# Rescheduling of the input-activation, context and rotary-table loads behind the first weight tiles

A Trainium2 kernel in raw Bass, reviewed for correctness before it was run.

## The reference

~~~python
import jax
import jax.numpy as jnp
from jax import lax
import numpy as np
D_MODEL = 2048
BATCH = 1
SEQ = 256
DEPTH = 1
GRID_W = 64
CTX_LEN = 256
HEAD_DIM = 128
N_Q_HEADS = 16
N_KV_HEADS = 4
Q_PER_KV = N_Q_HEADS // N_KV_HEADS
ATTN_WIDTH = N_Q_HEADS * HEAD_DIM
KV_WIDTH = N_KV_HEADS * HEAD_DIM
N_FOURIER_GROUPS = 4
FOURIER_GROUP_DIM = 256
FOURIER_WIDTH = N_FOURIER_GROUPS * FOURIER_GROUP_DIM
N_BRANCHES = 2
Q_END = ATTN_WIDTH
K_END = Q_END + KV_WIDTH
V_END = K_END + KV_WIDTH
F_END = V_END + FOURIER_WIDTH
IN_WIDTH = F_END + N_BRANCHES * D_MODEL
D_FF = 4 * D_MODEL
N_MOD = 6
Q_BLOCK = 128
ROPE_THETA = 10000.0
ROPE_AXIS_PAIRS = HEAD_DIM // 4
EPS = 1e-6
kernel_name = 'hybrid_gqa_fnet_adaln_prefix_block'
def rmsnorm(x, g):
    xf = x.astype(jnp.float32)
    xf = xf * lax.rsqrt(jnp.mean(xf * xf, axis=-1, keepdims=True) + EPS)
    return (xf * g.astype(jnp.float32)).astype(x.dtype)
def modulate(h, shift, scale):
    return h * (1 + scale) + shift
def axial_rope_tables(rows):
    inv = 1.0 / (ROPE_THETA ** (jnp.arange(ROPE_AXIS_PAIRS, dtype=jnp.float32) / ROPE_AXIS_PAIRS))
    row_ang = jnp.arange(rows, dtype=jnp.float32)[:, None] * inv
    col_ang = jnp.arange(GRID_W, dtype=jnp.float32)[:, None] * inv
    ang = jnp.concatenate([
        jnp.broadcast_to(row_ang[:, None, :], (rows, GRID_W, ROPE_AXIS_PAIRS)),
        jnp.broadcast_to(col_ang[None, :, :], (rows, GRID_W, ROPE_AXIS_PAIRS))], axis=-1)
    ang = ang.reshape(rows * GRID_W, 2 * ROPE_AXIS_PAIRS)
    return jnp.cos(ang), jnp.sin(ang)
def apply_rope(x, cos, sin):
    xf = x.astype(jnp.float32).reshape(x.shape[:-1] + (HEAD_DIM // 2, 2))
    x1, x2 = xf[..., 0], xf[..., 1]
    c = cos[None, :, None, :]
    s = sin[None, :, None, :]
    out = jnp.stack([x1 * c - x2 * s, x1 * s + x2 * c], axis=-1)
    return out.reshape(x.shape).astype(x.dtype)
def heads(t, n_heads):
    return t.reshape(t.shape[0], t.shape[1], n_heads, HEAD_DIM)
def block_attention(q, k, v):
    b, n = q.shape[0], q.shape[1]
    nblk = n // Q_BLOCK
    qb = q.reshape(b, nblk, Q_BLOCK, N_KV_HEADS, Q_PER_KV, HEAD_DIM).transpose(1, 0, 2, 3, 4, 5)
    scale = HEAD_DIM ** -0.5
    def one_block(q_blk):
        s = jnp.einsum('bqhgd,bkhd->bhgqk', q_blk, k).astype(jnp.float32) * scale
        p = jax.nn.softmax(s, axis=-1).astype(v.dtype)
        return jnp.einsum('bhgqk,bkhd->bqhgd', p, v)
    o = lax.map(one_block, qb)
    return o.transpose(1, 0, 2, 3, 4, 5).reshape(b, n, ATTN_WIDTH)
def fourier_mix(u):
    b, n = u.shape[0], u.shape[1]
    ug = u.astype(jnp.float32).reshape(b, n, N_FOURIER_GROUPS, FOURIER_GROUP_DIM)
    f = jnp.fft.fft2(ug, axes=(1, 3), norm='ortho').real
    return f.reshape(b, n, FOURIER_WIDTH).astype(u.dtype)
def merge_branches(attn_o, four_in, gate_logits, w_attn_o, w_fourier, w_out):
    a = attn_o @ w_attn_o
    f = fourier_mix(four_in) @ w_fourier
    g_a, g_f = jnp.split(gate_logits, N_BRANCHES, axis=-1)
    return (jax.nn.sigmoid(g_a) * a + jax.nn.sigmoid(g_f) * f) @ w_out
def sq_relu_mlp(h, w1, w2):
    return jnp.square(jax.nn.relu(h @ w1)) @ w2
def setup_inputs(seed: int = 0) -> dict:
    key = jax.random.key(seed)
    ks = jax.random.split(key, 17)
    def nrm(k, shape, scale):
        return jax.random.normal(k, shape, dtype=jnp.float32) * scale
    return {
        'x': nrm(ks[0], (BATCH, SEQ, D_MODEL), 1.0),
        'c': nrm(ks[1], (BATCH, D_MODEL), 1.0),
        'ctx': nrm(ks[2], (BATCH, CTX_LEN, D_MODEL), 1.0),
        'c_ctx': nrm(ks[3], (D_MODEL,), 1.0),
        'w_ada': nrm(ks[4], (DEPTH, D_MODEL, N_MOD * D_MODEL), 0.5 * D_MODEL ** -0.5),
        'b_ada': nrm(ks[5], (DEPTH, N_MOD * D_MODEL), 0.02),
        'norm1_g': 1.0 + nrm(ks[6], (DEPTH, D_MODEL), 0.02),
        'w_in': nrm(ks[7], (DEPTH, D_MODEL, IN_WIDTH), D_MODEL ** -0.5),
        'q_norm_g': 1.0 + nrm(ks[8], (DEPTH, HEAD_DIM), 0.02),
        'k_norm_g': 1.0 + nrm(ks[9], (DEPTH, HEAD_DIM), 0.02),
        'w_attn_o': nrm(ks[10], (DEPTH, ATTN_WIDTH, D_MODEL), ATTN_WIDTH ** -0.5),
        'w_fourier': nrm(ks[11], (DEPTH, FOURIER_WIDTH, D_MODEL), FOURIER_WIDTH ** -0.5),
        'w_out': nrm(ks[12], (DEPTH, D_MODEL, D_MODEL), D_MODEL ** -0.5),
        'norm2_g': 1.0 + nrm(ks[13], (DEPTH, D_MODEL), 0.02),
        'w1': nrm(ks[14], (DEPTH, D_MODEL, D_FF), D_MODEL ** -0.5),
        'w2': nrm(ks[15], (DEPTH, D_FF, D_MODEL), D_FF ** -0.5),
        'final_norm_g': 1.0 + nrm(ks[16], (D_MODEL,), 0.02),
    }
def reference(x, c, ctx, c_ctx, w_ada, b_ada, norm1_g, w_in, q_norm_g, k_norm_g,
              w_attn_o, w_fourier, w_out, norm2_g, w1, w2, final_norm_g):
    n_lat = x.shape[1]
    ROWS = n_lat // GRID_W
    cos, sin = axial_rope_tables(ROWS)
    xc = ctx
    for l in range(DEPTH):
        need_ctx_out = l < DEPTH - 1
        w_in_l = w_in[l]
        mod = jax.nn.silu(c) @ w_ada[l] + b_ada[l]
        mod_c = jax.nn.silu(c_ctx) @ w_ada[l] + b_ada[l]
        sh1, sc1, g1, sh2, sc2, g2 = jnp.split(mod[:, None, :], N_MOD, axis=-1)
        csh1, csc1, cg1, csh2, csc2, cg2 = jnp.split(mod_c, N_MOD, axis=-1)
        h = modulate(rmsnorm(x, norm1_g[l]), sh1, sc1)
        hc = modulate(rmsnorm(xc, norm1_g[l]), csh1, csc1)
        p = h @ w_in_l
        q = apply_rope(rmsnorm(heads(p[..., :Q_END], N_Q_HEADS), q_norm_g[l]), cos, sin)
        k = apply_rope(rmsnorm(heads(p[..., Q_END:K_END], N_KV_HEADS), k_norm_g[l]), cos, sin)
        v = heads(p[..., K_END:V_END], N_KV_HEADS)
        kc = rmsnorm(heads(hc @ w_in_l[:, Q_END:K_END], N_KV_HEADS), k_norm_g[l])
        vc = heads(hc @ w_in_l[:, K_END:V_END], N_KV_HEADS)
        k_all = jnp.concatenate([k, kc], axis=1)
        v_all = jnp.concatenate([v, vc], axis=1)
        o = block_attention(q, k_all, v_all)
        y = merge_branches(o, p[..., V_END:F_END], p[..., F_END:], w_attn_o[l], w_fourier[l], w_out[l])
        if need_ctx_out:
            qc = rmsnorm(heads(hc @ w_in_l[:, :Q_END], N_Q_HEADS), q_norm_g[l])
            pcr = hc @ w_in_l[:, V_END:]
            oc = block_attention(qc, kc, vc)
            yc = merge_branches(oc, pcr[..., :FOURIER_WIDTH], pcr[..., FOURIER_WIDTH:],
                                w_attn_o[l], w_fourier[l], w_out[l])
            xc = xc + cg1 * yc
            hc2 = modulate(rmsnorm(xc, norm2_g[l]), csh2, csc2)
            xc = xc + cg2 * sq_relu_mlp(hc2, w1[l], w2[l])
        x = x + g1 * y
        h2 = modulate(rmsnorm(x, norm2_g[l]), sh2, sc2)
        x = x + g2 * sq_relu_mlp(h2, w1[l], w2[l])
    return rmsnorm(x, final_norm_g)
_drawn_inputs = setup_inputs
def setup_inputs(seed=0):
    import zlib
    import numpy as np
    out = dict(_drawn_inputs(seed))
    spreads = {}
    factors = {'ctx': 6.324,
     'norm1_g': 8.0,
     'q_norm_g': 8.0,
     'k_norm_g': 8.0,
     'norm2_g': 5.904,
     'final_norm_g': 2.914}
    for name, (base, spread) in spreads.items():
        noise = np.random.default_rng([zlib.crc32(name.encode()), seed]).standard_normal(out[name].shape)
        drawn = base * np.exp(spread * noise) if base else spread * noise
        out[name] = jnp.asarray(drawn.astype(out[name].dtype))
    for name, factor in factors.items():
        out[name] = (out[name] * factor).astype(out[name].dtype)
    return out
~~~

## The kernel before

This version passed the check below.

Parts that the change does not touch are left out, as marked.

~~~python
from contextlib import ExitStack
import numpy as np
import concourse.bass as bass
from concourse import mybir
F32 = mybir.dt.float32
F32R = mybir.dt.float32r
ALU = mybir.AluOpType
ACT = mybir.ActivationFunctionType
AX = mybir.AxisListType
P = 128
D = 2048
T = 256
TB = T // P
KT = D // P
HD = 128
NH = 16
NKV = 4
QPK = NH // NKV
DFF = 4 * D
FW = 1024
FG = 256
NC = 1024
HC = 512
EPS = 1e-6
SCALE = HD ** -0.5
K0, V0, FO0, GA0, GF0 = 2048, 2560, 3072, 4096, 6144
RAW = 8
SPL = 4
AHEAD = 2
CHUNKS = [("K", 8), ("V", 8), ("F", 16), ("Q0", 16), ("Q1", 16), ("GA0", 16), ("GA1", 16),
          ("GF0", 16), ("GF1", 16), ("A0", 16), ("B0", 8), ("A1", 16), ("B1", 8), ("O0", 16), ("O1", 16)]
CI = {name: i for i, (name, _) in enumerate(CHUNKS)}
MODS = ["S0", "C0", "S1", "C1"]
MOD_BANKS = {"S0": (0, 1), "C0": (2, 3), "S1": (4, 7), "C1": (4, 7)}
K_AMONG = {("S1", 9): 1, ("S1", 15): 1}
TILES, _k = [], 0
for _name in MODS:
    for _n in range(KT):
        TILES.append((_name, _n))
        for _ in range(K_AMONG.get((_name, _n), 0)):
            TILES.append(("K", _k))
            _k += 1
MODS_END = len(TILES)
for _name, _n in CHUNKS:
    TILES += [(_name, k) for k in range(_k if _name == "K" else 0, _n)]
LAST = {name: m for m, (name, _) in enumerate(TILES)}
FIRST = {name: TILES.index((name, 0)) for name in LAST}
M1 = len(TILES)
N1 = DFF // NC
M2 = M1 + N1 * KT
N2 = DFF // P * (D // NC)
CI1 = len(CHUNKS)
ADA_COLS = [6, 7, 8, 9, 4, 5, 10, 11]
STREAM = []
ADA_AT = {}
ADA_END = {}
_units, _n = 0.0, 0
for _m, (_name, _k) in enumerate(TILES):
    STREAM.append(("M", _m, 0))
    _units += 0.0 if _m < MODS_END + 2 else 2.0 if _name in "KV" else 1.0
    ADA_AT[_m] = []
    while _n < 128 and _n < _units * 0.62:
        ADA_AT[_m].append(_n)
        STREAM.append(("A", _n // KT, _n % KT))
        if _n % KT == KT - 1:
            ADA_END[_m] = _n // KT
        _n += 1
assert _n == 128
S1 = len(STREAM)
STREAM_AT = {("M", m): i for i, (kind, m, _) in enumerate(STREAM) if kind == "M"}
SQX = {8 + 2 * n: n for n in range(4)}
XN = {16 + n: n for n in range(4)}
TAB_K = 21
MOD_COLS = {LAST[name] + (2 if p < 3 else 1): p for p, name in enumerate(MODS)}
XTR = {22 + 2 * n: (("x", "c")[n % 2], n // 2) for n in range(16)}
K_TILES = dict(CHUNKS)["K"]
K_AT = [TILES.index(("K", k)) for k in range(K_TILES)]
MODULATE = {K_AT[0] - 4: 0, K_AT[1] - 4: 1, K_AT[1] + 1: 2, K_AT[1] + 4: 3} | {K_AT[k]: k for k in range(4, K_TILES)}
FOUR1 = {FIRST["Q0"] + 1 + d: d for d in range(8)}
FOUR2 = {FIRST["Q0"] + 9 + g: g for g in range(4)}
KTR = {FIRST["V"] + 6 + t: t for t in range(4)}
ROPE_Q = {FIRST[f"Q{c}"] + 17 + g: (c, g) for c in range(2) for g in range(4)}
QTR = {FIRST[f"Q{c}"] + 19 + g: (c, g) for c in range(2) for g in range(4)}
UNITS = NH * TB
SLOT0 = FIRST["Q1"] + 8
SLOTS = {SLOT0 + 2 * u: u for u in range(UNITS + 3)}
OH = {SLOT0 + 2 * UNITS + 1 + g: g for g in range(4)}
OL = {SLOT0 + 2 * (UNITS + 2) + g: g for g in range(4)}
MTR = {FIRST["B0"] + 10 + g: (0, g) for g in range(4)} | {FIRST["O0"] + 1 + g: (1, g) for g in range(4)}
XS_NOW = 3
G1_LOAD, G2_LOAD, X_LOAD = FIRST["Q0"] + 24, FIRST["A0"] + 4, FIRST["A1"] + 20
ADA_SUM = {m + 1: jc for m, jc in ADA_END.items()}
ADA_SUM = {min(m, M1 - 1): jc for m, jc in ADA_SUM.items()}
MISC = [("vec", 0)]
for _m in range(M1):
    if _m in MOD_COLS:
        MISC.append(("mod", MOD_COLS[_m]))
    if _m in XTR:
        MISC.append(XTR[_m])
    if _m in ADA_SUM:
        MISC += [("ada", ADA_SUM[_m], h) for h in range(1 if ADA_SUM[_m] < 4 else 2)]
    if _m in KTR:
        MISC.append(("k", KTR[_m]))
    if _m in FOUR1:
        MISC.append(("four1", FOUR1[_m]))
    if _m in FOUR2:
        MISC.append(("four2", FOUR2[_m]))
    if _m in QTR:
        MISC.append(("q", QTR[_m]))
    if _m in MTR:
        MISC.append(("m", MTR[_m]))
MISC += [("xs", g) for g in range(8)]
MISC_AT, _uses = {}, {4: 0, 5: 0, 6: 0, 7: 0}
_busy_from = next(i for i, k in enumerate(MISC) if k == ("q", (0, 3))) + 1
_busy_to = next(i for i, k in enumerate(MISC) if k == ("m", (0, 0)))
_turn = 0
for _i, _key in enumerate(MISC):
    if _key[0] in ("vec", "mod", "x", "c"):
        _b = (5, 6)[_i % 2]
    elif _busy_from <= _i < _busy_to:
        _b = 5
    else:
        _b = (5, 6, 7)[_turn % 3]
        _turn += 1
    MISC_AT[_key] = (_b, _uses[_b])
    _uses[_b] += 1
HI = [("f", g) for g in range(4)] + [("o", g) for g in range(4)]
HI += [("m", k) for k in MTR.values()] + [("xs", k) for k in range(KT)]
HI_AT = {key: i + 1 for i, key in enumerate(HI)}
def block_program(nc, x, c, ctx_, c_ctx, w_ada, b_ada, norm1_g, w_in, q_norm_g, k_norm_g,
                  w_attn_o, w_fourier, w_out, norm2_g, w1, w2, final_norm_g,
                  identity, dft, rope_c, rope_s, out):
    with ExitStack() as stack:
        base = (nc.sbuf_base + 63) // 64 * 64
        where = {}
        at = base
        for region, size in [("raw", RAW * NC * 4 // 1024), ("wh", 16), ("wl", 16), ("acc", 8), ("h", 32), ("x", 16), ("c", 32),
                             ("q", 16), ("kv", 16), ("f", 16), ("p", 8), ("g1", 8)]:
            where[region] = at
            at += size * 1024
        small = [at]
        def place(name, shape, dt, region, skip=0):
            return nc.alloc_sbuf_tensor_at(name, shape, dt, offset=where[region] + skip)
        def little(name, shape, dt=F32):
            t = nc.alloc_sbuf_tensor_at(name, shape, dt, offset=small[0])
            n = 4
            for d in shape[1:]:
                n *= d
            small[0] += (n + 31) // 32 * 32
            return t
        raw = place("raw", [P, RAW, NC], F32, "raw")
        wh = place("wh", [P, SPL, NC], F32R, "wh")
        wl = place("wl", [P, SPL, NC], F32R, "wl")
        acc = place("acc", [P, 2, NC], F32, "acc")
        rows = place("rows", [P, P], F32, "acc")
        pair_sum = place("pair_sum", [4, 2], F32, "acc", 512)
        cc4 = place("cc4", [P, 4 * KT + P], F32R, "acc", 1024)
        hT = [place(f"hT{i}", [P, KT, T], F32R, "h", i * 16384) for i in range(2)]
        cT = [place(f"cT{i}", [P, KT, T], F32R, "c", i * 16384) for i in range(2)]
        oS = [place("oS0", [P, KT, T], F32R, "q"), place("oS1", [P, KT, T], F32R, "kv")]
        mT = [place(f"mT{i}", [P, KT, T], F32R, "h", i * 16384) for i in range(2)]
        h2T = [place(f"h2T{i}", [P, KT, T], F32R, "h", i * 16384) for i in range(2)]
        yT = [place(f"yT{i}", [P, FW // P, T], F32R, "f", i * 8192) for i in range(2)]
        hidS = [place(f"hidS{i}", [P, 2, 2, T], F32R, "f", 8192 + i * 4096) for i in range(2)]
        xt = place("xt", [P, TB, D], F32, "x")
        ct = place("ct", [P, TB, D], F32, "kv")
        junk_x = place("junk_x", [P, D], F32, "h")
        xhT = place("xhT", [P, KT, T], F32, "q")
        chT = place("chT", [P, KT, T], F32, "f")
# ... lines 170 to 193 left out
        dft_sb = place("dft_sb", [P, TB, 3 * FG], F32, "g1")
        ropeC = place("ropeC", [P, TB, HD], F32, "g1", TB * 3 * FG * 4)
        ropeS = place("ropeS", [P, TB, HD], F32, "g1", TB * (3 * FG + HD) * 4)
        g2row = place("g2row", [P, D], F32, "p")
        fgrow = place("fgrow", [P, D], F32, "g1")
# ... lines 199 to 211 left out
        tabS = little("tabS", [P, TB, HD])
        gq = little("gq", [P, 2, HD])
        ssx = little("ssx", [P, 4])
        ssk = little("ssk", [P, 16])
# ... lines 216 to 234 left out
        bank = [stack.enter_context(nc.psum_tensor(f"bank{i}", [P, HC], F32)) for i in range(8)]
        def sem(name):
            return stack.enter_context(nc.semaphore(name))
        vec_in = sem("vec_in")
        x_in = sem("x_in")
        ctx_in = sem("ctx_in")
        ident_in = sem("ident_in")
        dft_in = sem("dft_in")
        rope_in = sem("rope_in")
        raw_full = [sem(f"raw_full{i}") for i in range(RAW)]
        g1_in = sem("g1_in")
# ... lines 246 to 253 left out
        cc_ready = sem("cc_ready")
        cc4_hi = sem("cc4_hi")
        cc4_ready = sem("cc4_ready")
        modrow_ready = sem("modrow_ready")
        sqx_ready = sem("sqx_ready")
        rstd_ready = sem("rstd_ready")
        xn_ready = sem("xn_ready")
        gain_ready = sem("gain_ready")
        h_hi = sem("h_hi")
        h_tmp = sem("h_tmp")
        h_lo = sem("h_lo")
        wh_done = sem("wh_done")
        wl_done = sem("wl_done")
        gemm_done = sem("gemm_done")
        bank_full = sem("bank_full")
        bank_free = sem("bank_free")
        misc_full = {b: sem(f"misc_full{b}") for b in (5, 6, 7)}
        misc_free = {b: sem(f"misc_free{b}") for b in (5, 6, 7)}
        mac_step = sem("mac_step")
        g_done = sem("g_done")
        sqk_ready = sem("sqk_ready")
        sqq_ready = sem("sqq_ready")
        kn_ready = sem("kn_ready")
        qr_ready = sem("qr_ready")
        hi_done = sem("hi_done")
        s_done = sem("s_done")
        nb_ready = sem("nb_ready")
        exp_done = sem("exp_done")
        pn_ready = sem("pn_ready")
        pt_full = sem("pt_full")
        pt_ready = sem("pt_ready")
        pv_done = sem("pv_done")
        o_ready = sem("o_ready")
        ol_done = sem("ol_done")
        mid_done = sem("mid_done")
        x1_ready = sem("x1_ready")
        sq1_ready = sem("sq1_ready")
        xs_ready = sem("xs_ready")
        hT_full = sem("hT_full")
        hid_ready = sem("hid_ready")
        hs_hi = sem("hs_hi")
        hs_lo = sem("hs_lo")
        x2_ready = sem("x2_ready")
        sq2_ready = sem("sq2_ready")
        res_ready = sem("res_ready")
        block = stack.enter_context(nc.Block())
        def misc_wait_full(eng, key):
            b, n = MISC_AT[key]
            eng.wait_ge(misc_full[b], n + 1)
            return bank[b]
        def misc_wait_freed(eng, key):
            b, n = MISC_AT[key]
            eng.wait_ge(misc_free[b], n + 1)
        def wait_bank(eng, ci, last, b):
            if b < 3:
                eng.wait_ge(bank_full, 3 * ci + b + 1)
            else:
                eng.wait_ge(gemm_done, last + 1)
        @block.sync
        def _(sp):
            def slot_free(s):
                if s < RAW:
                    return
                kind, a, k = STREAM[s - RAW]
                if kind == "M":
                    sp.wait_ge(wl_done, a + 1)
                else:
                    sp.wait_ge(mac_step, a * KT + k + 1)
            def tile_source(m):
                name, k = TILES[m]
                r = slice(k * P, (k + 1) * P)
                if name in MODS:
                    chunk = "SC".index(name[0]) * 2 + int(name[1])
                    return w_ada[r, chunk * NC:(chunk + 1) * NC]
                if name in "KV":
                    col = K0 if name == "K" else V0
                    return w_in[2 * k * P:2 * (k + 1) * P, col:col + HC].rearrange("(t p) n -> p t n", p=P)
                col0 = {"F": FO0, "Q0": 0, "Q1": NC, "GA0": GA0, "GA1": GA0 + NC, "GF0": GF0, "GF1": GF0 + NC}
                if name in col0:
                    return w_in[r, col0[name]:col0[name] + NC]
                n = int(name[1])
                return {"A": w_attn_o, "B": w_fourier, "O": w_out}[name[0]][r, n * NC:(n + 1) * NC]
            for s, (kind, a, k) in enumerate(STREAM):
                if kind == "M" and a == G1_LOAD:
                    b, n = MISC_AT["four2", 3]
                    sp.wait_ge(misc_full[b], n + 1)
                    sp.dma_start(g1row[:], b_ada[2 * D:3 * D].partition_broadcast(P)).then_inc(g1_in, 16)
                if kind == "M" and a == G2_LOAD:
                    sp.wait_ge(pv_done, UNITS)
                    sp.dma_start(g2row[:], b_ada[5 * D:6 * D].partition_broadcast(P)).then_inc(g2_in, 16)
                if kind == "M" and a == X_LOAD:
                    sp.wait_ge(gemm_done, LAST["A1"] + 1)
                    sp.dma_start(x1[:], x.rearrange("(b p) n -> p b n", p=P)).then_inc(xr_in, 16)
                slot_free(s)
                if kind == "M":
                    src = tile_source(a)
                else:
                    src = w_ada[k * P:(k + 1) * P, ADA_COLS[a] * NC:(ADA_COLS[a] + 1) * NC]
                dst = raw[:, s % RAW, :]
                if kind == "M" and TILES[a][0] in "KV":
                    dst = dst.rearrange("p (t n) -> p t n", t=2)
                sp.dma_start(dst, src).then_inc(raw_full[s % RAW], 16)
            def load_w1(i, k):
                s = S1 + k
                if isinstance(i, int) and i == 0 and k < RAW:
                    slot_free(s)
                else:
                    sp.wait_ge(wl_done, i * KT + (M1 + k - RAW + 1))
                sp.dma_start(raw[:, s % RAW, :], w1[k * P:(k + 1) * P, bass.ts(i, NC)])\
                    .then_inc(raw_full[s % RAW], 16)
            for k in range(KT):
                load_w1(0, k)
            with nc.sync.Fori(1, N1) as i:
                for k in range(KT):
                    load_w1(i, k)
            with nc.sync.Fori(0, N2 // 8) as g:
                for j in range(8):
                    sp.wait_ge(wl_done, g * 8 + (M2 + j - RAW + 1))
                    sp.dma_start(raw[:, (S1 + j) % RAW, :],
                                 w2[bass.ds(g * 512 + (j // 2) * P, P), (j % 2) * NC:(j % 2 + 1) * NC])\
                        .then_inc(raw_full[(S1 + j) % RAW], 16)
            sp.wait_ge(x1_ready, 8)
            sp.dma_start(fgrow[:], final_norm_g.partition_broadcast(P)).then_inc(fg_in, 16)
            for b in range(TB):
                sp.wait_ge(res_ready, b + 1)
                sp.dma_start(out[b * P:(b + 1) * P, :], res[:, b, :]).then_inc(stored, 16)
            sp.wait_ge(stored, 16 * TB)
        @block.gpsimd
        def _(pool):
            nc.gpsimd.memset(ones[:], 1.0).then_inc(const_set, 1)
            nc.gpsimd.memset(cc4[:, 4 * KT:].bitcast(F32), 0.0).then_inc(const_set, 1)
            nc.gpsimd.memset(half_neg[:], -0.5).then_inc(const_set, 1)
            pool.wait_ge(const_set, 3)
            steps = [0]
            def then(ins):
                steps[0] += 1
                ins.then_inc(pool_step, 1)
                pool.wait_ge(pool_step, steps[0])
            def rstd(result, total, mean, width, n):
                then(nc.gpsimd.tensor_scalar(mean, total, 1.0 / width, EPS, ALU.mult, ALU.add))
                return nc.gpsimd.tensor_tensor(result, mean, half_neg[:, 0:n], ALU.pow)
            pool.wait_ge(sqx_ready, 4)
            rstd(rsx[:], ssx[:], msum[:, 0:4], D, 4).then_inc(rstd_ready, 1)
            for k in range(K_TILES):
                for vv, src in enumerate((xhT, chT)):
                    n = 2 * k + vv
                    misc_wait_freed(pool, (("x", "c")[vv], k))
                    pool.wait_ge(gain_ready, 1 if k < 4 else 2)
                    if n >= 2:
                        pool.wait_ge(h_lo, n - 1)
                    for j in range(2):
                        f = 2 * k + j
                        nc.gpsimd.tensor_scalar(hmod[:, vv, j, :], src[:, f, :], gain1[:, f, vv:vv + 1],
                                                mods[:, 0, f, vv:vv + 1], ALU.mult, ALU.add).then_inc(h_tmp, 1)
            pool.wait_ge(sqk_ready, 16)
            pool.wait_ge(rstd_ready, 1)
            rstd(rsk[:], ssk[:], msum[:], HD, 16).then_inc(rstd_ready, 1)
            for ch in range(2):
                pool.wait_ge(sqq_ready, 16 * (ch + 1))
                pool.wait_ge(rstd_ready, 2 + ch)
                then(rstd(rsq[:, ch, :], ssq[:, ch, :], msum[:], HD, 16))
                then(nc.gpsimd.tensor_scalar(qs[:, ch, :], rsq[:, ch, :], SCALE, None, ALU.mult))
                nc.gpsimd.tensor_scalar(nqs[:, ch, :], qs[:, ch, :], -1.0, None, ALU.mult).then_inc(rstd_ready, 1)
            for parts, result, seen, n in ((ss1, rs1, sq1_ready, 4), (ss2, rs2, sq2_ready, 5)):
                pool.wait_ge(seen, 8)
                pool.wait_ge(rstd_ready, n)
                then(nc.gpsimd.tensor_tensor(parts[:, :, 0:2], parts[:, :, 0:2], parts[:, :, 2:4], ALU.add))
                then(nc.gpsimd.tensor_tensor(msum2[:, 0:2], parts[:, :, 0], parts[:, :, 1], ALU.add))
                rstd(result[:], msum2[:, 0:2], msum2[:, 2:4], D, 2).then_inc(rstd_ready, 1)
        @block.scalar
        def _(act):
            act.dma_start(ident[:], identity).then_inc(ident_in, 16)
            for r in (0, 2):
                act.dma_start(pair_sum[r:r + 2, :], identity[0:2, 0:2]).then_inc(ident_in, 16)
            act.dma_start(rows[0:16, :], c.rearrange("(r n) -> r n", n=P)).then_inc(vec_in, 16)
            act.dma_start(rows[16:32, :], c_ctx.rearrange("(r n) -> r n", n=P)).then_inc(vec_in, 16)
            act.dma_start(rows[32:48, :], norm1_g.rearrange("(r n) -> r n", n=P)).then_inc(vec_in, 16)
            act.dma_start(rows[48:64, :], norm2_g.rearrange("(r n) -> r n", n=P)).then_inc(vec_in, 16)
            act.dma_start(rows[64:96, :], b_ada[0:2 * D].rearrange("(r n) -> r n", n=P)).then_inc(vec_in, 16)
            act.dma_start(rows[96:128, :], b_ada[3 * D:5 * D].rearrange("(r n) -> r n", n=P)).then_inc(vec_in, 16)
            act.dma_start(xt[:], x.rearrange("(b p) n -> p b n", p=P)).then_inc(x_in, 16)
            act.dma_start(ct[:], ctx_.rearrange("(b p) n -> p b n", p=P)).then_inc(ctx_in, 16)
            act.dma_start(ropeC[:], rope_c.rearrange("(b p) n -> p b n", p=P)).then_inc(rope_in, 16)
            act.dma_start(ropeS[:], rope_s.rearrange("(b p) n -> p b n", p=P)).then_inc(rope_in, 16)
            act.dma_start(gq[:, 0, :], q_norm_g.partition_broadcast(P)).then_inc(rope_in, 16)
            act.dma_start(gq[:, 1, :], k_norm_g.partition_broadcast(P)).then_inc(rope_in, 16)
            b0 = misc_wait_full(act, ("vec", 0))
            nc.scalar.activation(cols[:], b0[:, 0:P], ACT.Copy).then_inc(misc_free[MISC_AT["vec", 0][0]], 1)
            misc_wait_freed(act, ("vec", 0))
            nc.scalar.activation(th[:], cols[:, 0:2 * KT].rearrange("p (v k) -> p v k", v=2), ACT.Tanh, scale=0.5)\
                .then_inc(tanh_ready, 1)
            act.wait_ge(cc_ready, 1)
            nc.scalar.activation(cc4[:, 0:4 * KT].rearrange("p (k v) -> p k v", v=4)[:, :, 0:2], cc[:], ACT.Copy)\
                .then_inc(cc4_hi, 1)
            def split_hi(m_wait, slot_wait, s, m, n_raw):
                act.wait_ge(raw_full[s % RAW], n_raw)
                if slot_wait is not None:
                    act.wait_ge(gemm_done, slot_wait)
                nc.scalar.activation(wh[:, m % SPL, :], raw[:, s % RAW, :], ACT.Copy).then_inc(wh_done, 1)
            def modulate_hi(k):
                act.wait_ge(gain_ready, 1 if k < 4 else 2)
                for src, dst, vv in ((xhT, hT, 0), (chT, cT, 1)):
                    misc_wait_freed(act, (("x", "c")[vv], k))
                    for f in (2 * k, 2 * k + 1):
                        nc.scalar.activation(dst[0][:, f, :], src[:, f, :], ACT.Identity,
                                             bias=mods[:, 0, f, vv:vv + 1], scale=gain1[:, f, vv:vv + 1])\
                            .then_inc(h_hi, 1)
            def evacuate(name, func, dest, **kw):
                for b in range(4):
                    wait_bank(act, CI[name], LAST[name], b)
                    nc.scalar.activation(dest(b), bank[b][:], func, **kw).then_inc(bank_free, 1)
            def cut(t, col):
                return lambda b: t[:, b % 2, col + b // 2 * HC:col + (b // 2 + 1) * HC]
            def squares(src, junk, total, seen, n):
                for h in range(4):
                    if n + h:
                        act.wait_ge(seen, n + h)
                    nc.scalar.activation(junk(h), src(h), ACT.Square, accum_out=total(h)).then_inc(seen, 1)
            def post(m):
                name, k = TILES[m]
                if m in SQX:
                    n = SQX[m]
                    t, arrived = ((xt, x_in), (ct, ctx_in))[n // 2]
                    act.wait_ge(arrived, 16)
                    if n:
                        act.wait_ge(sqx_ready, n)
                    nc.scalar.activation(junk_x[:], t[:, n % 2, :], ACT.Square, accum_out=ssx[:, n:n + 1])\
                        .then_inc(sqx_ready, 1)
                if name in MODS and k == KT - 1:
                    p = MODS.index(name)
                    act.wait_ge(gemm_done, m + 1)
                    if p:
                        misc_wait_full(act, ("mod", p - 1))
                    for half in range(2):
                        nc.scalar.activation(modrow[:, half * HC:(half + 1) * HC], bank[MOD_BANKS[name][half]][0:4, :],
                                             ACT.Copy).then_inc(modrow_ready, 1)
                if m in XTR:
                    key = XTR[m]
                    b = misc_wait_full(act, key)
                    dst = {"x": xhT, "c": chT}[key[0]]
                    nc.scalar.activation(dst[:, 2 * key[1]:2 * key[1] + 2, :].rearrange("p f t -> p (f t)"), b[:],
                                         ACT.Copy).then_inc(misc_free[MISC_AT[key][0]], 1)
                if m == FIRST["V"]:
                    act.dma_start(dft_sb[:], dft.rearrange("(b p) n -> p b n", p=P)).then_inc(dft_in, 16)
                if m == LAST["K"]:
                    misc_wait_freed(act, ("x", 7))
                    evacuate("K", ACT.Copy, lambda b: kraw[:, b, :])
                if 0 <= m - LAST["K"] - 1 < 4:
                    t = m - LAST["K"] - 1
                    if t == 0:
                        act.wait_ge(bank_free, 4 * CI["K"] + 4)
                        act.wait_ge(const_set, 3)
                    squares(lambda h: kraw[:, t, h * HD:(h + 1) * HD], lambda h: krot[:, t, h * HD:(h + 1) * HD],
                            lambda h: ssk[:, 4 * t + h:4 * t + h + 1],
                            sqk_ready, 4 * t)
                if m == LAST["V"]:
                    misc_wait_freed(act, ("c", 7))
                    evacuate("V", ACT.Copy, lambda b: v[:, b, :])
                if m in KTR:
                    t = KTR[m]
                    b = misc_wait_full(act, ("k", t))
                    nc.scalar.activation(kT[:, :, t * P:(t + 1) * P], b[:].rearrange("p (h t) -> p h t", h=NKV),
                                         ACT.Copy).then_inc(misc_free[MISC_AT["k", t][0]], 1)
                if m == LAST["F"]:
                    evacuate("F", ACT.Copy, cut(fin, 0))
                if m in FOUR1:
                    d = FOUR1[m]
                    b = misc_wait_full(act, ("four1", d))
                    nc.scalar.activation(ab[:, d, :], b[:], ACT.Copy).then_inc(misc_free[MISC_AT["four1", d][0]], 1)
                if m in FOUR2:
                    g = FOUR2[m]
                    b = misc_wait_full(act, ("four2", g))
                    nc.scalar.activation(yT[0][:, 2 * g:2 * g + 2, :].rearrange("p f t -> p (f t)"), b[:], ACT.Copy)\
                        .then_inc(hi_done, 1)
                for ch in range(2):
                    if m == LAST[f"Q{ch}"]:
                        if ch:
                            act.wait_ge(qr_ready, 4)
                        evacuate(f"Q{ch}", ACT.Copy, cut(qraw, 0))
                    g = m - LAST[f"Q{ch}"] - 1
                    if 0 <= g < 4:
                        if g == 0:
                            act.wait_ge(bank_free, 4 * CI[f"Q{ch}"] + 4)
                            if ch == 0:
                                act.wait_ge(sqk_ready, 16)
                        squares(lambda h: qraw[:, g // 2, (g % 2 * 4 + h) * HD:(g % 2 * 4 + h + 1) * HD],
                                lambda h: qrot[:, g // 2, (g % 2 * 4 + h) * HD:(g % 2 * 4 + h + 1) * HD],
                                lambda h: ssq[:, ch, 4 * g + h:4 * g + h + 1], sqq_ready, 16 * ch + 4 * g)
                if m in QTR:
                    ch, g = QTR[m]
                    b = misc_wait_full(act, ("q", (ch, g)))
                    h0 = 8 * ch + g % 2 * 4
                    nc.scalar.activation(qT[:, h0:h0 + 4, g // 2 * P:(g // 2 + 1) * P],
                                         b[:].rearrange("p (h t) -> p h t", h=4), ACT.Copy)\
                        .then_inc(misc_free[MISC_AT["q", (ch, g)][0]], 1)
                if m in SLOTS:
                    u = SLOTS[m]
                    if u < UNITS:
                        h, t = divmod(u, TB)
                        col = 8 * t + h % 8
                        act.wait_ge(nb_ready, u + 1)
                        if u >= 2:
                            act.wait_ge(pt_full, u - 1)
                        nc.scalar.activation(probs[:, u % 2, :], bank[4][:], ACT.Exp, bias=nb[:, u:u + 1],
                                             scale=qs[:, h // 8, col:col + 1], accum_out=rsum[:, u:u + 1])\
                            .then_inc(exp_done, 1)
                    if 2 <= u < UNITS + 2:
                        w = u - 2
                        act.wait_ge(pt_full, w + 1)
                        if w >= 2:
                            act.wait_ge(pv_done, w - 1)
                        nc.scalar.activation(probsT[:, w % 2, :, :].rearrange("p k q -> p (k q)"), bank[6][:], ACT.Copy)\
                            .then_inc(pt_ready, 1)
                    if 3 <= u:
                        w = u - 3
                        h, t = divmod(w, TB)
                        act.wait_ge(pv_done, w + 1)
                        nc.scalar.activation(oT[:, h, t * P:(t + 1) * P], bank[7][:, 0:P], ACT.Copy)\
# ... lines 572 to 607 left out
            for m, (name, k) in enumerate(TILES):
                s = STREAM_AT["M", m]
                split_hi(m, m - SPL + 1 if m >= SPL else None, s, m, 16 * (s // RAW + 1))
                if m in MODULATE:
                    modulate_hi(MODULATE[m])
                if m >= AHEAD:
                    post(m - AHEAD)
            def hi_1(i, k):
                s = S1 + k
# ... lines 617 to 621 left out
            for k in range(KT):
                hi_1(0, k)
                if k < AHEAD:
                    post(M1 - AHEAD + k)
                if k == AHEAD - 1:
                    for g in range(XS_NOW):
                        modulate2_hi(g)
                if AHEAD <= k and XS_NOW + k - AHEAD < 8:
                    modulate2_hi(XS_NOW + k - AHEAD)
            with nc.scalar.Fori(1, N1) as i:
                for k in range(KT):
# ... lines 633 to 661 left out
        def _(dve):
# ... lines 663 to 675 left out
            def rope_tables(which):
                pair = gq[:, which, :].rearrange("p (j two) -> p j two", two=2)
                for t in range(TB):
                    then(nc.vector.tensor_tensor(tabC[:, t, :], ropeC[:, t, :], gq[:, which, :], ALU.mult))
                    s_in = ropeS[:, t, :].rearrange("p (j two) -> p j two", two=2)
                    s_out = tabS[:, t, :].rearrange("p (j two) -> p j two", two=2)
                    for e in range(2):
# ... lines 683 to 742 left out
            def post(m):
                if m in XN:
                    n = XN[m]
                    dve.wait_ge(rstd_ready, 1)
                    t = (xt, ct)[n // 2]
                    nc.vector.tensor_scalar(t[:, n % 2, :], t[:, n % 2, :], rsx[:, n:n + 1], None, ALU.mult)\
                        .then_inc(xn_ready, 1)
                if m == TAB_K:
                    dve.wait_ge(rope_in, 64)
                    rope_tables(1)
                if m in MOD_COLS and MOD_COLS[m] < 3:
                    mod_columns(MOD_COLS[m])
                if m in ADA_SUM:
# ... lines 756 to 768 left out
                    else:
                        row, arrived = ((g1row, g1_in), (g2row, g2_in))[(jc - 4) // 2]
                        dve.wait_ge(arrived, 16)
                        for half in range(2):
                            b = misc_wait_full(dve, ("ada", jc, half))
# ... lines 774 to 777 left out
                if 0 <= t < 4:
# ... lines 779 to 784 left out
                    else:
                        then(nc.vector.tensor_tensor(d3, s3, gq[:, 1, :].unsqueeze(1).to_broadcast([P, NKV, HD]), ALU.mult))
                    if t == 3:
                        dve.wait_ge(rstd_ready, 2)
# ... lines 789 to 882 left out
            for m, (name, k) in enumerate(TILES):
# ... lines 884 to 888 left out
                for j in ADA_AT[m]:
                    mac(j)
                if m >= AHEAD:
                    post(m - AHEAD)
            def lo_1(i, k):
                split_lo(i * KT + (M1 + k + 1), S1 + k, k)
# ... lines 895 to 905 left out
            for k in range(KT):
                lo_1(0, k)
                if k < AHEAD:
                    post(M1 - AHEAD + k)
                if k == AHEAD - 1:
                    dve.wait_ge(rstd_ready, 5)
                    for half in range(2):
# ... lines 913 to 916 left out
                    for g in range(XS_NOW):
                        modulate2_lo(g)
                if AHEAD <= k and XS_NOW + k - AHEAD < 8:
                    modulate2_lo(XS_NOW + k - AHEAD)
            with nc.vector.Fori(1, N1) as i:
                for k in range(KT):
# ... lines 923 to 955 left out
        def _(pe):
# ... lines 957 to 980 left out
            pe.wait_ge(ident_in, 48)
            pe.wait_ge(vec_in, 96)
            pe.wait_ge(const_set, 3)
            b, full = misc_take(("vec", 0))
# ... lines 985 to 992 left out
            def hook(m):
                if m in MOD_COLS:
# ... lines 995 to 1000 left out
                    ins.then_inc(full, 1)
                if m in XTR:
                    key = XTR[m]
                    pe.wait_ge(xn_ready, {"x": 2, "c": 4}[key[0]])
                    token_transposes(key, {"x": xt, "c": ct}[key[0]], 2 * key[1])
                if m in ADA_SUM:
                    jc = ADA_SUM[m]
# ... lines 1008 to 1198 left out
def constants():
# ... lines 1200 to 1209 left out
    return {
        "identity": np.eye(P, dtype=np.float32),
        "dft": np.concatenate([cos, sin, -sin], axis=1).astype(np.float32),
        "rope_c": np.repeat(c, 2, axis=1).astype(np.float32),
        "rope_s": np.stack([-s, s], axis=-1).reshape(T, HD).astype(np.float32),
    }
INPUTS = ["x", "c", "ctx", "c_ctx", "w_ada", "b_ada", "norm1_g", "w_in", "q_norm_g", "k_norm_g", "w_attn_o",
          "w_fourier", "w_out", "norm2_g", "w1", "w2", "final_norm_g"]
def kernel(**inputs):
# ... lines 1219 to 1228 left out
    for name, a in arrays.items():
        args.append(nc.dram_tensor(name, a.shape, mybir.dt.from_np(a.dtype), kind="ExternalInput").ap())
    out = nc.dram_tensor("out_0", (T, D), F32, kind="ExternalOutput").ap()
# ... lines 1232 to 1235 left out
~~~

## The change

The change takes the large x, ctx and rotary-table loads off the head of the Scalar queue, so that the small vectors and the first weight tiles get the DMA bandwidth first. x and ctx are loaded as four 128-row blocks, spaced over the early tiles through `X_IN`. The rotary tables follow just before the Vector engine builds its K table at `TAB_K`. The squares, normalisation and transposes move a few tiles later to match, and the Sync queue holds its fourth tile until the vectors have landed.

~~~diff
--- before.py
+++ after.py
@@ -67,13 +67,14 @@
         _n += 1
 assert _n == 128
 S1 = len(STREAM)
 STREAM_AT = {("M", m): i for i, (kind, m, _) in enumerate(STREAM) if kind == "M"}
-SQX = {8 + 2 * n: n for n in range(4)}
-XN = {16 + n: n for n in range(4)}
-TAB_K = 21
+X_IN = {2 * n: n for n in range(4)}
+SQX = {9 + 2 * n: n for n in range(4)}
+XN = {18 + n: n for n in range(4)}
+TAB_K = 30
 MOD_COLS = {LAST[name] + (2 if p < 3 else 1): p for p, name in enumerate(MODS)}
-XTR = {22 + 2 * n: (("x", "c")[n % 2], n // 2) for n in range(16)}
+XTR = {23 + 2 * n: (("x", "c")[n % 2], n // 2) for n in range(16)}
 K_TILES = dict(CHUNKS)["K"]
 K_AT = [TILES.index(("K", k)) for k in range(K_TILES)]
 MODULATE = {K_AT[0] - 4: 0, K_AT[1] - 4: 1, K_AT[1] + 1: 2, K_AT[1] + 4: 3} | {K_AT[k]: k for k in range(4, K_TILES)}
 FOUR1 = {FIRST["Q0"] + 1 + d: d for d in range(8)}
@@ -344,8 +345,10 @@
                 if kind == "M" and a == X_LOAD:
                     sp.wait_ge(gemm_done, LAST["A1"] + 1)
                     sp.dma_start(x1[:], x.rearrange("(b p) n -> p b n", p=P)).then_inc(xr_in, 16)
                 slot_free(s)
+                if s == 3:
+                    sp.wait_ge(vec_in, 96)
                 if kind == "M":
                     src = tile_source(a)
                 else:
                     src = w_ada[k * P:(k + 1) * P, ADA_COLS[a] * NC:(ADA_COLS[a] + 1) * NC]
@@ -430,14 +433,8 @@
             act.dma_start(rows[32:48, :], norm1_g.rearrange("(r n) -> r n", n=P)).then_inc(vec_in, 16)
             act.dma_start(rows[48:64, :], norm2_g.rearrange("(r n) -> r n", n=P)).then_inc(vec_in, 16)
             act.dma_start(rows[64:96, :], b_ada[0:2 * D].rearrange("(r n) -> r n", n=P)).then_inc(vec_in, 16)
             act.dma_start(rows[96:128, :], b_ada[3 * D:5 * D].rearrange("(r n) -> r n", n=P)).then_inc(vec_in, 16)
-            act.dma_start(xt[:], x.rearrange("(b p) n -> p b n", p=P)).then_inc(x_in, 16)
-            act.dma_start(ct[:], ctx_.rearrange("(b p) n -> p b n", p=P)).then_inc(ctx_in, 16)
-            act.dma_start(ropeC[:], rope_c.rearrange("(b p) n -> p b n", p=P)).then_inc(rope_in, 16)
-            act.dma_start(ropeS[:], rope_s.rearrange("(b p) n -> p b n", p=P)).then_inc(rope_in, 16)
-            act.dma_start(gq[:, 0, :], q_norm_g.partition_broadcast(P)).then_inc(rope_in, 16)
-            act.dma_start(gq[:, 1, :], k_norm_g.partition_broadcast(P)).then_inc(rope_in, 16)
             b0 = misc_wait_full(act, ("vec", 0))
             nc.scalar.activation(cols[:], b0[:, 0:P], ACT.Copy).then_inc(misc_free[MISC_AT["vec", 0][0]], 1)
             misc_wait_freed(act, ("vec", 0))
             nc.scalar.activation(th[:], cols[:, 0:2 * KT].rearrange("p (v k) -> p v k", v=2), ACT.Tanh, scale=0.5)\
@@ -470,12 +467,21 @@
                         act.wait_ge(seen, n + h)
                     nc.scalar.activation(junk(h), src(h), ACT.Square, accum_out=total(h)).then_inc(seen, 1)
             def post(m):
                 name, k = TILES[m]
+                if m in X_IN:
+                    n = X_IN[m]
+                    t, source, arrived = ((xt, x, x_in), (ct, ctx_, ctx_in))[n // 2]
+                    act.dma_start(t[:, n % 2, :], source[n % 2 * P:(n % 2 + 1) * P, :]).then_inc(arrived, 16)
+                if m == TAB_K - AHEAD:
+                    act.dma_start(ropeC[:], rope_c.rearrange("(b p) n -> p b n", p=P)).then_inc(rope_in, 16)
+                    act.dma_start(ropeS[:], rope_s.rearrange("(b p) n -> p b n", p=P)).then_inc(rope_in, 16)
+                    act.dma_start(gq[:, 0, :], q_norm_g.partition_broadcast(P)).then_inc(rope_in, 16)
+                    act.dma_start(gq[:, 1, :], k_norm_g.partition_broadcast(P)).then_inc(rope_in, 16)
                 if m in SQX:
                     n = SQX[m]
                     t, arrived = ((xt, x_in), (ct, ctx_in))[n // 2]
-                    act.wait_ge(arrived, 16)
+                    act.wait_ge(arrived, 16 * (n % 2 + 1))
                     if n:
                         act.wait_ge(sqx_ready, n)
                     nc.scalar.activation(junk_x[:], t[:, n % 2, :], ACT.Square, accum_out=ssx[:, n:n + 1])\
                         .then_inc(sqx_ready, 1)
~~~

## The check

The check is the build for the chip, then a run in the instruction-level simulator with its race detector on. The run must end, and the outputs must be finite and agree with the reference within bounds. The ways it can end:

A. it passes
B. a data race: two accesses to the same memory (SBUF, PSUM or DRAM) that nothing orders, a PSUM bank conflict among them
C. a semaphore race: a wait that different increments can meet, or an increment or clear that is not ordered with a wait and can change what the wait sees
D. deadlock or hang: instructions wait on each other for ever, whether the build finds the cycle, the simulator stops, or the run times out
E. NaN or inf turns up in an output or on the way
F. wrong values: finite, but they differ from the reference by more than the check allows
G. a read of memory that was never written or still holds another tile's data, or an access out of bounds
H. the build refuses the kernel: no space, an operand or instruction that the hardware rules do not allow, or a check of the builder such as low-precision accumulation
I. the chip stops the program with an error

## The review, before the run

**Tile numbering.** S0 is tiles 0–15, C0 is 16–31 and S1 starts at 32. K0 is at 42, K1 at 49, and C1 is 50–65. `post(m)` runs in iteration m+2.

**x_in and ctx_in (highest risk).** Each semaphore formerly had one DMA and a wait of 16. Each now has two DMAs of 16.
- Scalar issues block 0 of x in `post(0)` and block 1 in `post(2)`, both with `.then_inc(arrived, 16)` on `x_in`. ctx does the same in `post(4)` and `post(6)` on `ctx_in`.
- No wait on `x_in` stands between the two issues. The intervening `raw_full` waits concern Sync's weight DMAs and prove nothing about block 0.
- In `post(9)`, `act.wait_ge(arrived, 16 * (n % 2 + 1))` asks for 16 and then Square reads `xt[:, 0, :]`. Both DMAs were issued by then, so 32 increments are possible and any 16 satisfy the wait. Block 1 alone can meet it, or a mixture of the engines of both.
- `post(13)` has the same form on `ctx_in`.
- The waits in `post(11)` and `post(15)` ask for 32, the full total, and are sound.

The Trainium skill's DMA page says completion is not FIFO per issuing engine. It also says two in-flight DMAs sharing a semaphore can satisfy a wait meant for the first, and asks for one semaphore per in-flight slot. By iteration 11 both blocks have probably landed, so the values would likely be right. The ordering is still not proven, which is what a race detector examines.

The visible old code never does this. `vec_in` is awaited at 96, `ident_in` at 48, `rope_in` at 64 and `stored` at `16 * TB`, all totals. `raw_full` has one semaphore per slot, reissued behind `slot_free`. The passing version therefore gives no evidence that two unordered DMAs with a partial wait are tolerated.

**rope_in.** Four DMAs are issued in Scalar `post(28)`, iteration 30. Vector waits for 64 in `post(30)`, iteration 32. That is the full total, and Scalar needs nothing from that Vector step. The region `g1` has no earlier writer in the shown code; `dft_sb` occupies separate bytes and loads later.

**vec_in on Sync.** `if s == 3` waits for 96. The six DMAs stand at the head of Scalar's program with no wait before them, so there is no cycle.

**Squares to normalisation to transposes.**
- `sqx_ready` reaches 4 in Scalar `post(15)`, iteration 17. GpSimd then raises `rstd_ready`.
- Vector scales in `post(18)` to `post(21)`. By then x and ctx are fully awaited.
- PE `hook(23)` needs `xn_ready` 2, available from Vector iteration 21. `hook(25)` needs 4, available from iteration 23. No cycle.
- `junk_x` overlays `hT`, whose first write is `MODULATE` at iteration 38. Successive Squares are ordered by `sqx_ready`.

**Misc banks 5 and 6.** `XTR` becomes odd, 23 to 53. At m=33 the list now has mod1 and then c2, where c2 used to precede mod1. The shown hook code also takes `MOD_COLS` before `XTR`, so `MISC_AT` follows it. mod1 takes bank 6 after c1 (m=29), and c2 takes bank 5 after x2 (m=31). x2 is freed in Scalar `post(31)`, after its modrow copies, and that step needs `gemm_done` 32, mod0 full (m=17) and x2 full (m=31). x3 then waits for Vector to free mod1. No cycle.

**Modulation.** k=0 at 38 needs transposes 23 and 25. k=3 at 53 needs 35 and 37. k=7 at 71 needs 51 and 53, evacuated by iteration 55. All arrive in time.

**Shapes and numerics.** `source[n % 2 * P:(n % 2 + 1) * P, :]` into `t[:, n % 2, :]` matches the old `(b p) n -> p b n`. The arithmetic is unchanged.

**Least trusted place.** The 16-count waits in `post(9)` and `post(13)`. A detector that treats DMAs of one queue as completing in order would accept them. One that reports the unproven read instead of the semaphore would call it a data race.

Chances: A 0.20, B 0.06, C 0.67, D 0.03, E 0.005, F 0.01, G 0.01, H 0.01, I 0.005

Forecast: C

## The result

The version failed with a semaphore race.

~~~text
SemaphoreRace: Activation (I-1380) waits for semaphore $101 x_in >= 16, which can be met by Activation (I-1349) (incremented it to 16) and also by Activation (I-1355) (incremented it to 32): on hardware the wait may pass after either.
~~~

## The repair

A later version passed the same check. Against the failing version:

~~~diff
--- before.py
+++ after.py
@@ -231,20 +231,19 @@
         nb = little("nb", [P, UNITS])
         rsum = little("rsum", [P, UNITS])
         rinv = little("rinv", [P, UNITS])
         print(small[0], nc.sbuf_usable_end)
         assert small[0] <= nc.sbuf_usable_end, (small[0], nc.sbuf_usable_end)
         bank = [stack.enter_context(nc.psum_tensor(f"bank{i}", [P, HC], F32)) for i in range(8)]
         def sem(name):
             return stack.enter_context(nc.semaphore(name))
         vec_in = sem("vec_in")
-        x_in = sem("x_in")
-        ctx_in = sem("ctx_in")
+        tokens_in = [sem(f"tokens_in{n}") for n in range(4)]
         ident_in = sem("ident_in")
         dft_in = sem("dft_in")
         rope_in = sem("rope_in")
         raw_full = [sem(f"raw_full{i}") for i in range(RAW)]
         g1_in = sem("g1_in")
         g2_in = sem("g2_in")
         xr_in = sem("xr_in")
         fg_in = sem("fg_in")
         stored = sem("stored")
@@ -464,29 +463,29 @@
             def squares(src, junk, total, seen, n):
                 for h in range(4):
                     if n + h:
                         act.wait_ge(seen, n + h)
                     nc.scalar.activation(junk(h), src(h), ACT.Square, accum_out=total(h)).then_inc(seen, 1)
             def post(m):
                 name, k = TILES[m]
                 if m in X_IN:
                     n = X_IN[m]
-                    t, source, arrived = ((xt, x, x_in), (ct, ctx_, ctx_in))[n // 2]
-                    act.dma_start(t[:, n % 2, :], source[n % 2 * P:(n % 2 + 1) * P, :]).then_inc(arrived, 16)
+                    t, source = ((xt, x), (ct, ctx_))[n // 2]
+                    act.dma_start(t[:, n % 2, :], source[n % 2 * P:(n % 2 + 1) * P, :]).then_inc(tokens_in[n], 16)
                 if m == TAB_K - AHEAD:
                     act.dma_start(ropeC[:], rope_c.rearrange("(b p) n -> p b n", p=P)).then_inc(rope_in, 16)
                     act.dma_start(ropeS[:], rope_s.rearrange("(b p) n -> p b n", p=P)).then_inc(rope_in, 16)
                     act.dma_start(gq[:, 0, :], q_norm_g.partition_broadcast(P)).then_inc(rope_in, 16)
                     act.dma_start(gq[:, 1, :], k_norm_g.partition_broadcast(P)).then_inc(rope_in, 16)
                 if m in SQX:
                     n = SQX[m]
-                    t, arrived = ((xt, x_in), (ct, ctx_in))[n // 2]
-                    act.wait_ge(arrived, 16 * (n % 2 + 1))
+                    t = (xt, ct)[n // 2]
+                    act.wait_ge(tokens_in[n], 16)
                     if n:
                         act.wait_ge(sqx_ready, n)
                     nc.scalar.activation(junk_x[:], t[:, n % 2, :], ACT.Square, accum_out=ssx[:, n:n + 1])\
                         .then_inc(sqx_ready, 1)
                 if name in MODS and k == KT - 1:
                     p = MODS.index(name)
                     act.wait_ge(gemm_done, m + 1)
                     if p:
                         misc_wait_full(act, ("mod", p - 1))
~~~

## Why

**The lines.** The old code loaded x with one DMA that raised `x_in` by 16, and the wait for 16 was its whole total. The change splits it into two:

- `X_IN = {2 * n: n for n in range(4)}` places block 0 of x in `post(0)` and block 1 in `post(2)`.
- Both end in `.then_inc(arrived, 16)`, with `arrived` equal to `x_in` for n = 0 and n = 1.
- `SQX = {9 + 2 * n: n for n in range(4)}` places the readers in `post(9)` and `post(11)`, with `act.wait_ge(arrived, 16 * (n % 2 + 1))`.

**The arithmetic.** `post(m)` runs in iteration m + 2 of the Scalar loop. Block 0 is issued in iteration 2, block 1 in iteration 4, and the first reader waits in iteration 11.

Block 1 is issued without any wait on `x_in`. The `raw_full` and `gemm_done` waits in between concern weight tiles, which say nothing about block 0. When the reader asks for 16, the semaphore can therefore receive 32 in all, from two transfers that no wait in the program orders. Sixteen can be met by block 0 or by block 1; on a chip, where each DMA engine adds its own increment, a mixture of the two can reach it as well.

The tool reports this directly. The wait "x_in >= 16" can be met by I-1349, which took the semaphore to 16 in the simulated run, and by I-1355, which took it to 32. Only n = 0 asks `x_in` for 16, and `x_in` is incremented by the two x blocks alone. The repair confirms that no other use exists, because it deletes the name and touches only these places. The wait in `post(11)` asks for 32, the total, and is not ambiguous.

`ctx_in` has the same form: two loads in `post(4)` and `post(6)`, and a wait for 16 in `post(13)`. The message names `x_in` alone, so no report on `ctx_in` was seen.

**The repair.** Three edits remove the fault:

- `tokens_in = [sem(f"tokens_in{n}") for n in range(4)]` gives each block its own semaphore.
- `.then_inc(tokens_in[n], 16)` ties each load to its own.
- `act.wait_ge(tokens_in[n], 16)` waits for that semaphore's whole total.

Each wait can now be met only by the transfer whose bytes the Square reads. That is a cure, because the missing order between load and read is supplied. The changed tuples `((xt, x), (ct, ctx_))` and `(xt, ct)[n // 2]` only drop the old semaphore names.

**What has nothing to do with it.** The repair leaves the rest of the change in place and passes. That covers the moved `XN`, `TAB_K` and `XTR`, the Sync wait `sp.wait_ge(vec_in, 96)`, and the later rotary loads. The latter put four DMAs on `rope_in`, but their only wait shown asks for 64, the total.

**Not settled.** No run shows whether the simulated values would have been right. Keeping the shared semaphores and waiting for 32 at both readers of each would also remove the ambiguity, at the price of the first Square waiting for both blocks; not run.

## On a chip

The fault is real on a chip in principle: the Trainium skill's DMA page says that completions are not in order for one issuing engine, and that two DMAs in flight on one semaphore can let a wait pass before the first has landed, with stale data observed in one test. Here, by the code, the first Square could read block 0 too early and spoil `ssx[:, 0:1]`, and so the norm of the first 128 tokens; the in-place scaling itself reads landed blocks, since it follows `sqx_ready` 4 and hence the waits for 32. With seven iterations between the second issue and the wait it may rarely show, and no chip run was shown.

## The review in hindsight

The review was right, both in cause and in letter. The deciding step was to count what the semaphore could hold at the wait, not only what the wait asked for: "Both DMAs were issued by then, so 32 increments are possible and any 16 satisfy the wait." It also checked that nothing between the two issues waits on `x_in`, and set aside the `raw_full` waits as concerning other transfers.

Comparing the old code's waits was useful. It showed that every visible semaphore with several DMAs in flight at once was awaited at its total, so the earlier pass gave no licence for a partial wait. It applied the same test to `rope_in` and found 64 to be the full sum.

It named the rival reading, a data race, and gave it 0.06; the message names the wait itself. Its remark that both blocks "have probably landed" by iteration 11 is a guess about timing that no run shows, but the forecast did not rest on it.

## What to carry to other kernels

When one load is split into several, recount its semaphore: unless a wait has ordered the transfers, a wait for less than everything that may have been issued by then can be met by the wrong transfer, even if all come from one queue in order. Give each transfer that may be in flight its own semaphore, or wait for the total. Waits on other semaphores between the issues do not help unless they depend on the earlier transfer's completion.
